# A change to a kernel

A Trainium2 kernel in Tile for eight cores. Each change is traced through the code before it is run; then its result is given, and at the end why.

## The inputs

From the reference program:

~~~python
D_MODEL = 1024
BATCH = 1
SEQ = 512
DEPTH = 1
DEC_BATCH = 1
DEC_SEQ = 1024
PAST_LEN = 128
N_FOURIER_GROUPS = 4
FOURIER_GROUP_DIM = 128
FOURIER_WIDTH = N_FOURIER_GROUPS * FOURIER_GROUP_DIM
N_RET_HEADS = 8
RET_QK_DIM = 64
RET_V_DIM = 128
RET_QK_WIDTH = N_RET_HEADS * RET_QK_DIM
RET_V_WIDTH = N_RET_HEADS * RET_V_DIM
CHUNK = 128
ROPE_THETA = 10000.0
D_FF = 2816
CONV_WIDTH = 3
NORM_EPS = 1e-6
GN_EPS = 1e-5
IN_SPLITS = [FOURIER_WIDTH, RET_QK_WIDTH, RET_QK_WIDTH, RET_V_WIDTH, RET_V_WIDTH, D_MODEL, D_MODEL]
IN_WIDTH = sum(IN_SPLITS)
kernel_name = "hybrid_fnet_retention_convglu_encoder"
_drawn_inputs = setup_float32
def setup_float32(seed: int = 0) -> dict:
    key = jax.random.key(0)
    ks = jax.random.split(key, 16)
    f32 = jnp.float32
    gamma0 = 1.0 - 2.0 ** (-5.0 - np.arange(N_RET_HEADS, dtype=np.float32))
    logit0 = jnp.asarray(np.log(gamma0 / (1.0 - gamma0)).astype(np.float32))
    decay_logit = logit0[None, None, :] + 0.05 * jax.random.normal(ks[7], (DEPTH, 2, N_RET_HEADS), f32)
    return {
        "x_prompt": jax.random.normal(ks[0], (BATCH, SEQ, D_MODEL), f32),
        "x_sample": jax.random.normal(ks[1], (DEC_BATCH, DEC_SEQ, D_MODEL), f32),
        "norm1_g": 1.0 + 0.02 * jax.random.normal(ks[2], (DEPTH, D_MODEL), f32),
        "w_in": jax.random.normal(ks[3], (DEPTH, D_MODEL, IN_WIDTH), f32) * D_MODEL ** -0.5,
        "w_four_proj": jax.random.normal(ks[4], (DEPTH, FOURIER_WIDTH, D_MODEL), f32) * FOURIER_WIDTH ** -0.5,
        "w_ret_proj": jax.random.normal(ks[5], (DEPTH, RET_V_WIDTH, D_MODEL), f32) * RET_V_WIDTH ** -0.5,
        "w_out": jax.random.normal(ks[6], (DEPTH, D_MODEL, D_MODEL), f32) * D_MODEL ** -0.5,
        "ret_decay_logit": decay_logit,
        "norm2_g": 1.0 + 0.02 * jax.random.normal(ks[8], (DEPTH, D_MODEL), f32),
        "w_up": jax.random.normal(ks[9], (DEPTH, D_MODEL, 2 * D_FF), f32) * D_MODEL ** -0.5,
        "conv_w": jax.random.normal(ks[10], (DEPTH, CONV_WIDTH, D_FF), f32) * CONV_WIDTH ** -0.5,
        "conv_b": 0.01 * jax.random.normal(ks[11], (DEPTH, D_FF), f32),
        "w_down": jax.random.normal(ks[12], (DEPTH, D_FF, D_MODEL), f32) * D_FF ** -0.5,
        "final_norm_g": 1.0 + 0.02 * jax.random.normal(ks[13], (D_MODEL,), f32),
    }
def setup_float32(seed=0):
    import zlib
    import numpy as np
    out = dict(_drawn_inputs(seed))
    spreads = {}
    factors = {'norm1_g': 3.409, 'norm2_g': 4.077, 'conv_b': 23.395, 'final_norm_g': 7.509}
    for name, (base, spread) in spreads.items():
        noise = np.random.default_rng([zlib.crc32(name.encode()), seed]).standard_normal(out[name].shape)
        drawn = base * np.exp(spread * noise) if base else spread * noise
        out[name] = __import__('jax').numpy.asarray(drawn.astype(out[name].dtype))
    for name, factor in factors.items():
        out[name] = (out[name] * factor).astype(out[name].dtype)
    return out
def setup_inputs():
    return {k: jnp.asarray(v).astype(jnp.bfloat16) for k, v in setup_float32(0).items()}
~~~

## The kernel

This version passes the check below. Lines that stand in the diff are not repeated here, as marked.

~~~python
import math
import ml_dtypes
import numpy as np
import concourse.bass as bass
import concourse.tile as tile
from concourse import mybir
from concourse.libnrt import (
    PhysicalAddress,
    get_dma_mask_from_physical,
    logical_to_physical_core_id,
)
BF = mybir.dt.bfloat16
F32 = mybir.dt.float32
I32 = mybir.dt.int32
AF = mybir.ActivationFunctionType
OP = mybir.AluOpType
AX = mybir.AxisListType
NCOL = 1542
PB = 2
SB = 516
def input_shard_spec():
    return {"ret_decay_logit": (None, None, ("core_a", "core_b", "hbm"))}
def _tables():
    t = {}
# ... lines 25 to 33 stand in the diff
        tab = np.stack([np.cos(a), -np.sin(a)], 0).reshape(2, k, 128, n)
        return tab.transpose(2, 0, 1, 3).astype(ml_dtypes.bfloat16)
    t["fs"] = seq(512)
    t["fp"] = seq(256)
    p1 = 2 * np.pi * np.arange(512) / 1024
    p2 = 2 * np.pi * np.arange(256) / 512
    tw = np.concatenate(
        [np.cos(p1).reshape(4, 128), np.cos(p2).reshape(2, 128), np.sin(p1).reshape(4, 128), np.sin(p2).reshape(2, 128)], 0
    )
    t["tw"] = tw.T.astype(np.float32)
    a = 2 * np.pi * ((np.arange(128)[:, None] * np.arange(128)[None, :]) % 128) / 128
    cc, ss = np.cos(a) / math.sqrt(128), np.sin(a) / math.sqrt(128)
    t["ch"] = np.concatenate(
        [cc[:, :64], ss[:, :64], cc[:, 64:], ss[:, 64:]], 1
    ).astype(ml_dtypes.bfloat16)
    j = np.arange(128)[:, None].astype(np.float64)
    i = np.arange(128)[None, :].astype(np.float64)
    eq = np.where(j < 64, i + 1, 128 - i)
    pos = np.concatenate([eq, np.maximum(i - j, 0), np.maximum(j - i, 0), 127 - j, j, t.pop("tw")], 1)
    t["pos"] = pos.astype(np.float32)
    t["pair"] = (np.equal.outer(np.arange(128) % 64, np.arange(128) % 64) / 1024).astype(np.float32)
    t["id"] = np.eye(128).astype(ml_dtypes.bfloat16)
    return t
def _a2a_masks(src_phys, dst_phys):
    taken = 0
    out = {}
    order = sorted(range(8), key=lambda r: bin(get_dma_mask_from_physical(src_phys, dst_phys[r])).count("1"))
    for r in order:
        free = get_dma_mask_from_physical(src_phys, dst_phys[r]) & ~taken
        es = [e for e in range(16) if free >> e & 1][:2]
        assert len(es) == 2
        m = sum(1 << e for e in es)
        taken |= m
        out[r] = m
    return out
def kernel(tc: tile.TileContext, ins: dict, outs: list) -> None:
    nc = tc.nc
    tabs = {k: nc.inline_tensor(v, name="tab_" + k) for k, v in _tables().items()}
    x_p, x_s = ins["x_prompt"], ins["x_sample"]
    w_in = ins["w_in"]
    pid = nc.partition_id()
    with (
        tc.sbuf_pool(name="big", bufs=1) as big,
        tc.psum_pool(name="ps", bufs=1) as ps,
    ):
        A1, A2, BB, CC = 0, 49408, 49408 + 90112, 49408 + 90112 + 49152
        cnt = [0]
        def at(off, shape, dt, name):
            return big.tile(shape, dt, name=name, offset=off)
        class Bump:
            def __init__(self, off, end):
                self.off, self.end = off, end
            def __call__(self, shape, dt, name):
                n = int(np.prod(shape[1:])) * mybir.dt.size(dt)
                n = (n + 31) // 32 * 32
                t = at(self.off, shape, dt, name)
                self.off += n
                assert self.off <= self.end, (name, self.off, self.end)
                return t
        def mm(shape=(128, 512)):
            cnt[0] += 1
            return ps.tile(list(shape), F32, name=f"mm{cnt[0]}", tag="mm", bufs=5)
        def tr():
            cnt[0] += 1
            return ps.tile([128, 8, 128], BF, name=f"tr{cnt[0]}", tag="tr", bufs=3)
        c = Bump(CC, CC + 24128)
        ident = c([128, 128], BF, "ident")
        ones = c([128, 128], BF, "ones")
        vecs = c([128, 128], F32, "vecs")
        xo = c([128, 8, 196], BF, "xo")
        uo = c([128, 8, 196], BF, "uo")
        sgr = c([128, 8, 196], BF, "sgr")
        ta = c([128, 8, 196], BF, "ta")
# ... lines 107 to 115 stand in the diff
        a = Bump(A2, A2 + 90112)
        o_raw = a.off
        wf = a([128, 8, 128], BF, "wf")
        wqk = a([128, 8, 128], BF, "wqk")
        wv = a([128, 8, 128], BF, "wv")
        qq = at(o_raw, [128, 12, 128], BF, "qq")
        zk = at(o_raw + 3072, [128, 12, 128], BF, "zk")
        o_t = a.off
        wfT = a([128, 8, 128], BF, "wfT")
# ... lines 125 to 143 stand in the diff
        proj = a([128, 12, 384], BF, "proj")
        qkT = a([128, 3, 8, 128], BF, "qkT")
        qfbT = a([128, 12, 128], BF, "qfbT")
        sT = a([128, 12, 128], BF, "sT")
        S = a([128, 12, 128], F32, "S")
        Sb = a([128, 12, 128], BF, "Sb")
        o_osq = a.off
        osq = [a([128, 4, 128], BF, f"osq{i}") for i in range(2)]
        sqs = at(o_osq, [128, 1024], BF, "sqs")
        rtok = [a([128, 4, 128], BF, f"rtok{i}") for i in range(2)]
        ybuf = a([64, NCOL], BF, "ybuf")
        rbuf = a([128, NCOL], BF, "rbuf")
        wg = [at(BB + 8192 * i, [128, 8, 512], BF, f"wg{i}") for i in range(6)]
        wfour = at(A1 + 24672, [128, 4, 1024], BF, "wfour")
        wret = at(A1 + 24672 + 8192, [128, 8, 1024], BF, "wret")
        wout = at(A1, [128, 8, 1024], BF, "wout")
        sc = nc.scalar
        sy = nc.sync
# ... lines 162 to 168 stand in the diff
            gp.memset(rbuf[:, lo:hi], 0.0)
# ... lines 170 to 175 stand in the diff
        sc.dma_start(out=wf[:], in_=w_k[:, :, bass.ds((pid // 2) * 128, 128)])
        sc.dma_start(out=wqk[:, :, 0:64], in_=w_k[:, :, bass.ds(pid * 64 + 512, 64)])
# ... lines 178 to 183 stand in the diff
        for i in range(3, 5):
            sy.dma_start(out=xt[i][:], in_=x_s[0, 128 * i : 128 * (i + 1), :])
        sy.dma_start(out=pos[:], in_=tabs["pos"][:, :])
        for i in range(5, 8):
            sy.dma_start(out=xt[i][:], in_=x_s[0, 128 * i : 128 * (i + 1), :])
        sy.dma_start(out=rope[:], in_=tabs["rope"][:, :, :])
        for i in range(4):
            sy.dma_start(out=xt[8 + i][:], in_=x_p[0, 128 * i : 128 * (i + 1), :])
        sy.dma_start(out=wg[0][:], in_=w_k[:, :, 2560:3072])
        sy.dma_start(out=fsT[:], in_=tabs["fs"][:, :, :, :])
        sy.dma_start(out=wg[1][:], in_=w_k[:, :, 3072:3584])
        sy.dma_start(out=fpT[:], in_=tabs["fp"][:, :, :, :])
        sy.dma_start(out=vrows[8:16, :], in_=ins["norm2_g"][0].rearrange("(k p) -> k p", p=128))
        sy.dma_start(out=vrows[16:82, :], in_=ins["conv_w"][0].flatten().rearrange("(k p) -> k p", p=128))
# ... lines 198 to 206 stand in the diff
            y0 = ti.bitcast(F32)
            src = y0
            for _ in range(2):
                ve.tensor_tensor(out=t, in0=src, in1=src, op=OP.mult)
                ve.scalar_tensor_tensor(out=t, in0=t, scalar=-0.5, in1=v, op0=OP.mult, op1=OP.mult)
                ve.scalar_tensor_tensor(out=y, in0=t, scalar=1.5, in1=src, op0=OP.add, op1=OP.mult)
                src = y
        g1 = vecs[:, 104:112]
        g2 = vecs[:, 8:16]
        lgx = small[:, 0:2]
        lab = small[:, 2:4]
        lg = small[:, 4:6]
        lgq = small[:, 6:7]
        kd = small[:, 7:9]
        g128 = small[:, 9:10]
        ve.tensor_copy(out=lgx, in_=lgb[:])
        ve.tensor_scalar(out=lab, in0=lgx, scalar1=-1.0, scalar2=None, op0=OP.mult)
        ve.tensor_tensor(out=lab, in0=lab, in1=lgx, op=OP.min)
        sc.activation(out=lab, in_=lab, func=AF.Exp)
        sc.activation(out=lab, in_=lab, func=AF.Ln, bias=1.0)
        ve.scalar_tensor_tensor(out=lg, in0=lgx, scalar=0.0, in1=lab, op0=OP.min, op1=OP.subtract)
        ve.tensor_copy(out=lgq[0:64], in_=lg[0:64, 0:1])
        ve.tensor_copy(out=lgq[64:128], in_=lg[64:128, 1:2])
        sc.activation(out=g128, in_=lgq, func=AF.Exp, scale=128.0)
        def decay():
            sc.activation(out=qdec[:], in_=pos[:, 0:128], func=AF.Exp, scale=lgq)
            ve.tensor_scalar(out=dtm[:], in0=pos[:, 128:256], scalar1=lg[:, 0:1], scalar2=None, op0=OP.mult)
            ve.scalar_tensor_tensor(
                out=dtm[:], in0=pos[:, 256:384], scalar=lg[:, 1:2], in1=dtm[:], op0=OP.mult, op1=OP.add
            )
            sc.activation(out=dmat[:], in_=dtm[:], func=AF.Exp)
# ... lines 238 to 243 stand in the diff
            ve.tensor_copy(out=g1, in_=vp[:, 0, 0:8])
            wp = tr()
            for k in range(8):
                pe.transpose(wp[:, k, :], wf[:, k, :], ident[:])
            ve.tensor_copy(out=wfT[:], in_=wp[:])
            for half in range(2):
                wm = mm()
                for k in range(4):
                    pe.matmul(
                        wm[:, 128 * k : 128 * (k + 1)], lhsT=wfT[:, 4 * half + k, :], rhs=chn[:], start=True, stop=True
                    )
                ve.tensor_tensor(
                    out=wall[:, 4 * half : 4 * half + 4, 0:128],
                    in0=wm[:].rearrange("p (k n) -> p k n", k=4),
# ... lines 258 to 281 stand in the diff
            for k in range(8):
                pe.transpose(p[:, k, :], xt[t][:, 128 * k : 128 * (k + 1)], ident[:])
            sc.activation(out=sqs[:], in_=xt[t][:], func=AF.Square, accum_out=ssq[:, t : t + 1])
            ve.tensor_copy(out=xT[:, :, coff[t] : coff[t] + 128], in_=p[:])
        def rst(lo, hi):
            ve.tensor_scalar(
                out=ssq[:, lo:hi], in0=ssq[:, lo:hi], scalar1=1.0 / 1024, scalar2=1e-6, op0=OP.mult, op1=OP.add
            )
            q0, q1 = next(scr), next(scr)
            newton(rstd[:, lo:hi], ssq[:, lo:hi], small[:, q0 : q0 + 4], small[:, q1 : q1 + 4].bitcast(I32))
        def project(t):
            p = mm()
            for k in range(8):
                pe.matmul(
                    p[:, 0:384], lhsT=xT[:, k, coff[t] : coff[t] + 128], rhs=wall[:, k, :], start=k == 0, stop=k == 7
                )
            sc.activation(out=proj[:, t, :], in_=p[:, 0:384], func=AF.Copy, scale=rstd[:, t : t + 1])
        rcnt = [0]
# ... lines 300 to 320 stand in the diff
            for i in range(4):
                pe.transpose(p[:, i, :], qq[:, t0 + i, :], ident[:])
            for i in range(4):
                pe.transpose(p[:, 4 + i, :], zk[:, t0 + i, :], ident[:])
            g = t0 // 4
            sc.activation(out=qkT[:, g, :, :], in_=p[:], func=AF.Copy)
            ve.tensor_tensor(
                out=qfbT[:, t0 : t0 + 4, :], in0=qkT[:, g, 0:4, :],
                in1=qdec[:].unsqueeze(1).to_broadcast([128, 4, 128]), op=OP.mult,
            )
            s = mm()
            for i in range(4):
                pe.matmul(s[:, 128 * i : 128 * (i + 1)], lhsT=qkT[:, g, 4 + i, :], rhs=qkT[:, g, i, :], start=True, stop=True)
            ve.tensor_tensor(
                out=sT[:, t0 : t0 + 4, :], in0=s[:].rearrange("p (t n) -> p t n", t=4),
                in1=dmat[:].unsqueeze(1).to_broadcast([128, 4, 128]), op=OP.mult,
            )
        def ret_states(t0, n):
            kvs = []
# ... lines 340 to 360 stand in the diff
            ocnt[0] += 1
            o = mm()
            for i in range(4):
                t = t0 + i
                sl = o[:, 128 * i : 128 * (i + 1)]
# ... lines 366 to 375 stand in the diff
            p = tr()
            for i in range(4):
                pe.transpose(p[:, i, :], rtok[u][:, i, :], ident[:])
            sc.activation(
                out=rbuf[:, coff[t0] : coff[t0] + 512], in_=p[:, 0:4, :].rearrange("p t n -> p (t n)"), func=AF.Copy, scale=0.5
            )
        def fourier(t0, n, tab, l0, s0):
            h = n // 2
            f0 = proj[:, t0 : t0 + h, 0:128]
            f1 = proj[:, t0 + h : t0 + n, 0:128]
            lc, ls = lhsC[:, l0 : l0 + h, :], lhsS[:, l0 : l0 + h, :]
            ve.tensor_tensor(out=lc[:, :, 0:64], in0=f0[:, :, 0:64], in1=f1[:, :, 0:64], op=OP.add)
            ve.tensor_tensor(out=ls[:, :, 0:64], in0=f0[:, :, 64:128], in1=f1[:, :, 64:128], op=OP.add)
            o, m1, m2 = (ftm[:, i, 0:h, :] for i in range(3))
            gp.tensor_tensor(out=o, in0=f0, in1=f1, op=OP.subtract)
            ve.tensor_tensor(out=m1, in0=o, in1=tw[:, l0 : l0 + h].unsqueeze(2).to_broadcast([128, h, 128]), op=OP.mult)
            ve.tensor_tensor(out=m2, in0=o, in1=tw[:, 6 + l0 : 6 + l0 + h].unsqueeze(2).to_broadcast([128, h, 128]), op=OP.mult)
            ve.tensor_tensor(out=lc[:, :, 64:128], in0=m1[:, :, 0:64], in1=m2[:, :, 64:128], op=OP.subtract)
            ve.tensor_tensor(out=ls[:, :, 64:128], in0=m2[:, :, 0:64], in1=m1[:, :, 64:128], op=OP.add)
            p = mm()
            N = 64 * n
            for k in range(h):
                pe.matmul(p[:, 0:N], lhsT=lc[:, k, :], rhs=tab[:, 0, k, :], start=k == 0, stop=False)
                pe.matmul(p[:, 0:N], lhsT=ls[:, k, :], rhs=tab[:, 1, k, :], start=False, stop=k == h - 1)
# ... lines 400 to 420 stand in the diff
        for t in range(2, 4):
            xpose(t)
        rst(0, 4)
        gp.memset(zk[:, :, 0:64], 0.0)
        for t in range(4, 8):
            xpose(t)
            project(t - 4)
        rst(4, 8)
        decay()
        ropes(0, 0)
        for t in range(8, 12):
# ... lines 432 to 440 stand in the diff
        ret_scores(4)
        ret_states(0, 8)
        ropes(8, 0)
        fourier(0, 8, fsT, 0, SB)
# ... lines 445 to 451 stand in the diff
        ret_out(8)
        with tc.collective(replica_groups=[list(range(8))], shared_outs=[yrecv[:], rrecv[:]], sems=1) as cc:
            for arm in tc.SwitchCoreId([mybir.EngineType.Pool], n=256):
                h = arm.logical % 8
                base = arm.logical - h
                phys = [logical_to_physical_core_id(base + r, node_id_4=arm.node_id_4, trn_type="TRN2") for r in range(8)]
                masks = _a2a_masks(arm.pa.phys, phys)
                trs = []
                for r in range(8):
                    pa = PhysicalAddress.from_phys(phys[r])
                    def dst(ap):
                        return bass.Dst(ap, rid=pa.rid, pnc=pa.pnc, write_sem=cc.sems[0].sem)
                    hp = 64 * (h % 2)
                    ps0, ss0 = PB - 1 + 64 * r, SB - 1 + 128 * r
                    trs.append(
                        bass.RemoteDMATransfer(
                            dma_engine_mask=masks[r],
                            pieces=[
                                ([ybuf[:, ps0 : ps0 + 66]], [dst(yrecv[hp : hp + 64, h // 2, 0:66])]),
                                ([ybuf[:, ss0 : ss0 + 130]], [dst(yrecv[hp : hp + 64, h // 2, 66:196])]),
                                ([rbuf[:, ps0 : ps0 + 66]], [dst(rrecv[:, h, 0:66])]),
                                ([rbuf[:, ss0 : ss0 + 130]], [dst(rrecv[:, h, 66:196])]),
                            ],
                            alu_op=bass.HOSTGEN_ALU_COPY,
# ... lines 476 to 482 stand in the diff
                mt = m + e
                for k in range(8):
                    pe.matmul(
                        p[:, 196 * e : 196 * (e + 1)], lhsT=wg[mt // 4][:, k, 128 * (mt % 4) : 128 * (mt % 4 + 1)],
                        rhs=uo[:, k, :], start=k == 0, stop=k == 7,
                    )
            dst_t = (sgr, ta, tb)[m // 8]
            j = m % 8
            p3 = p[:, 0:392].rearrange("p (e n) -> p e n", e=2)
            sc.activation(out=dst_t[:, j : j + 2, :], in_=p3, func=AF.Tanh, scale=0.5)
            if m < 8:
                ve.scalar_tensor_tensor(
                    out=sgr[:, j : j + 2, :], in0=sgr[:, j : j + 2, :], scalar=1.0, in1=p3, op0=OP.add, op1=OP.mult
# ... lines 496 to 501 stand in the diff
        for k in range(0, 8, 4):
            ve.tensor_tensor(out=rrecv[:, k : k + 4, :], in0=rrecv[:, k : k + 4, :], in1=sgr[:, k : k + 4, :], op=OP.mult)
        for m in range(8):
            p = mm()
            for k in range(4):
                pe.matmul(p[:, 0:196], lhsT=wfour[:, k, 128 * m : 128 * (m + 1)], rhs=yrecv[:, k, :], start=k == 0, stop=k == 3)
            for k in range(8):
                pe.matmul(p[:, 196:392], lhsT=wret[:, k, 128 * m : 128 * (m + 1)], rhs=rrecv[:, k, :], start=k == 0, stop=k == 7)
            ve.scalar_tensor_tensor(out=ta[:, m, :], in0=ta[:, m, :], scalar=1.0, in1=p[:, 0:196], op0=OP.add, op1=OP.mult)
            ve.scalar_tensor_tensor(out=tb[:, m, :], in0=tb[:, m, :], scalar=1.0, in1=p[:, 196:392], op0=OP.add, op1=OP.mult)
            ve.tensor_tensor(out=ta[:, m, :], in0=ta[:, m, :], in1=tb[:, m, :], op=OP.add)
        x2 = xo
        for m in range(8):
            p = mm()
            for k in range(8):
                pe.matmul(p[:, 0:196], lhsT=wout[:, k, 128 * m : 128 * (m + 1)], rhs=ta[:, k, :], start=k == 0, stop=k == 7)
            ve.scalar_tensor_tensor(out=x2[:, m, :], in0=p[:, 0:196], scalar=0.5, in1=xo[:, m, :], op0=OP.mult, op1=OP.add)
            sc.activation(out=uo[:, m, :], in_=x2[:, m, :], func=AF.Copy, scale=g2[:, m : m + 1])
            sc.activation(out=tb[:, m, :], in_=x2[:, m, :], func=AF.Square)
        wu = []
        wu_k = ins["w_up"][0].rearrange("(k p) n -> p k n", p=128)
# ... lines 523 to 530 stand in the diff
        for i in range(11):
            d = at(A1 + 4096 * i, [128, 2, 1024], BF, f"wd{i}")
            wd.append(d)
        for i in (6, 7, 8, 9, 10, 0, 1, 2, 3, 4, 5):
            sy.dma_start(out=wd[i][:], in_=wd_k[:, 2 * i : 2 * i + 2, :])
        fg = ins["final_norm_g"].rearrange("(h n) -> h n", h=2)
        for h in range(2):
            sy.dma_start(out=fing[64 * h : 64 * h + 64, :], in_=fg[h : h + 1, :].to_broadcast([64, 512]))
        sy.dma_start(out=pair[:], in_=tabs["pair"][:, :])
        outb = [b([128, 512], BF, f"outb{i}") for i in range(3)]
        fsq = b([128, 512], BF, "fsq")
        hgs = [b([128, 196], BF, f"hg{i}") for i in range(3)]
# ... lines 543 to 552 stand in the diff
            p = mm()
            for k in range(8):
                pe.matmul(p[:, 0:196], lhsT=g[:, k, cs], rhs=uo[:, k, :], start=k == 0, stop=k == 7)
            for k in range(8):
                pe.matmul(p[:, 196:392], lhsT=v[:, k, cs], rhs=uo[:, k, :], start=k == 0, stop=k == 7)
            return p
        def up_post(i, p):
            hg, hc, ge = hgs[i % 3], hcs[i % 3], ges[i % 3]
            def cw(j):
                return vecs[:, 16 + 22 * j + i : 17 + 22 * j + i]
            ve.tensor_tensor(out=hg[:], in0=p[:, 0:196], in1=r2, op=OP.mult)
            sc.activation(out=hc[:], in_=hg[:, 1:195], func=AF.Identity, scale=cw(1), bias=vecs[:, 82 + i : 83 + i])
            ve.scalar_tensor_tensor(out=hc[:], in0=hg[:, 0:194], scalar=cw(0), in1=hc[:], op0=OP.mult, op1=OP.add)
            ve.scalar_tensor_tensor(out=hc[:], in0=hg[:, 2:196], scalar=cw(2), in1=hc[:], op0=OP.mult, op1=OP.add)
            sc.activation(out=ge[:], in_=hc[:], func=AF.Gelu)
# ... lines 568 to 585 stand in the diff
                        p[64 * hf : 64 * hf + 64, 128 * m : 128 * (m + 1)], lhsT=x2[:, 4 * hf + m, h0 + 1 : h0 + 65],
                        rhs=ident[:], start=m == 0, stop=False,
                    )
            for i in range(22):
                for hf in range(2):
                    pe.matmul(
# ... lines 592 to 597 stand in the diff
            pe.matmul(q[:, 0:1], lhsT=pair[:], rhs=f[0], start=True, stop=True)
            ve.tensor_scalar(out=f[1], in0=q[:, 0:1], scalar1=1e-6, scalar2=None, op0=OP.add)
            newton(f[2], f[1], f[3], f[4].bitcast(I32))
            ve.scalar_tensor_tensor(out=ob[:], in0=p[:], scalar=f[2], in1=fing[:], op0=OP.mult, op1=OP.mult)
            rv = recv[bi]
            with tc.collective(
                replica_groups=[list(range(8))], shared_outs=[rv[:]], sems=1, alternate_barrier_sems=True
            ) as cc:
                for arm in tc.SwitchCoreId([mybir.EngineType.Pool], n=256):
                    r = arm.logical % 8
                    base = arm.logical - r
                    phys = [
                        logical_to_physical_core_id(base + q, node_id_4=arm.node_id_4, trn_type="TRN2") for q in range(8)
                    ]
                    pa = PhysicalAddress.from_phys(phys[0])
                    d = bass.Dst(rv[:, r, :], rid=pa.rid, pnc=pa.pnc, write_sem=cc.sems[0].sem)
                    cc.remote_dma_fused(
                        [
                            bass.RemoteDMATransfer(
                                dma_engine_mask=get_dma_mask_from_physical(arm.pa.phys, phys[0]),
                                srcs=[ob[:]], dsts=[d], alu_op=bass.HOSTGEN_ALU_COPY,
                            )
                        ]
# ... lines 621 to 633 stand in the diff
~~~

## The check

Each version is built for the chip and then run in the instruction-level simulator with its race detector on. The run must end, and the outputs must be finite and agree with the reference within bounds. A version can fail by a data race, a semaphore race, a deadlock, NaN or inf, wrong values, a read of memory that it has not written, or a refusal by the build. The simulator fills memory that was never written with NaN and refuses most reads of bytes that still belong to an earlier tile. Tile gives a tile its slot at its first write; tiles of one tag take their slots in the order in which the code first writes them, while other ready work may be reordered; a deadlock over slots is found when the kernel is built.

## Change 1, to the kernel above

~~~diff
--- before.py
+++ after.py
@@ -25,9 +25,8 @@
     inv = 10000.0 ** (-np.arange(0, 64, 2, dtype=np.float64) / 64)
     ang = np.arange(1024)[:, None] * inv[None, :]
     c, s = np.cos(ang), np.sin(ang)
-    cq, sq = c / 8, s / 8
-    rope = np.concatenate([cq, cq, c, c, -sq, sq, -s, s], axis=1)
-    t["rope"] = rope.reshape(8, 128, 256).transpose(1, 0, 2).astype(ml_dtypes.bfloat16)
+    rope = np.concatenate([c, -s, s], axis=1)
+    t["rope"] = rope.reshape(8, 128, 96).transpose(1, 0, 2).astype(ml_dtypes.bfloat16)
     def seq(n):
         a = 2 * np.pi * ((np.arange(n)[:, None] * np.arange(n)[None, :]) % n) / n
         k = n // 128
@@ -107,9 +106,10 @@
         tb = c([128, 8, 196], BF, "tb")
         yrecv = c([128, 4, 196], BF, "yrecv")
         rrecv = c([128, 8, 196], BF, "rrecv")
-        fing = c([128, 512], BF, "fing")
-        small = c([128, 128], F32, "small")
-        pair = c([128, 128], F32, "pair")
+        small = c([128, 144], F32, "small")
+        identf = c([128, 128], F32, "identf")
+        onesf = c([128, 128], F32, "onesf")
+        dg = c([128, 196], F32, "dg")
         lgb = c([128, 2], BF, "lgb")
         xT = at(A1, [128, 8, NCOL], BF, "xT")
         xt = [at(A1 + 24672 + 2048 * i, [128, 1024], BF, f"xt{i}") for i in range(12)]
@@ -125,19 +125,19 @@
         vrows = a([128, 128], BF, "vrows")
         vrows1 = a([128, 128], BF, "vrows1")
         chn = a([128, 128], BF, "chn")
-        kfb = a([128, 12, 128], BF, "kfb")
+        kf0 = a([128, 12, 128], BF, "kf0")
+        kb0 = a([128, 12, 128], BF, "kb0")
         wall = a([128, 8, 384], BF, "wall")
         fsT = a([128, 2, 4, 512], BF, "fsT")
         fpT = a([128, 2, 2, 256], BF, "fpT")
         lhsC = a([128, 6, 128], BF, "lhsC")
         lhsS = a([128, 6, 128], BF, "lhsS")
         ftm = a([128, 3, 4, 128], BF, "ftm")
-        rope = a([128, 8, 256], BF, "rope")
+        rope = a([128, 8, 96], BF, "rope")
         rtmp = [a([128, 4, 128], BF, f"rtmp{i}") for i in range(4)]
         pos = a([128, 398], F32, "pos")
         tw = pos[:, 386:398]
-        own_r = a([128, 3, 196], F32, "own_r")
-        own_i = a([128, 196], F32, "own_i")
+        rob = a([128, 196], BF, "rob")
         dtm = a([128, 128], F32, "dtm")
         qdec = a([128, 128], BF, "qdec")
         dmat = a([128, 128], BF, "dmat")
@@ -162,7 +162,10 @@
         ve = nc.vector
         gp = nc.gpsimd
         pe = nc.tensor
-        gp.memset(S[:], 0.0)
+        gp.memset(S[:, 0, :], 0.0)
+        gp.memset(S[:, 8, :], 0.0)
+        gp.memset(kf0[:, :, 64:128], 0.0)
+        gp.memset(kb0[:, :, 0:64], 0.0)
         for lo, hi in ((0, 2), (514, 516), (1540, 1542)):
             gp.memset(xT[:, :, lo:hi], 0.0)
             gp.memset(ybuf[:, lo:hi], 0.0)
@@ -170,6 +173,7 @@
         w_k = w_in[0].rearrange("(k p) n -> p k n", p=128)
         ve.memset(vrows1[:], 0.0)
         ve.memset(ones[:], 1.0)
+        gp.memset(onesf[:], 1.0)
         ve.memset(vrows[:], 0.0)
         sc.dma_start(out=vrows1[0:8, :], in_=ins["norm1_g"][0].rearrange("(k p) -> k p", p=128))
         sc.dma_start(out=lgb[:], in_=ins["ret_decay_logit"][0].rearrange("a b -> b a").to_broadcast([128, 2]))
@@ -178,6 +182,7 @@
         sc.dma_start(out=wqk[:, :, 64:128], in_=w_k[:, :, bass.ds(pid * 64 + 1024, 64)])
         sc.dma_start(out=wv[:], in_=w_k[:, :, bass.ds(pid * 128 + 1536, 128)])
         sy.dma_start(out=ident[:], in_=tabs["id"][:, :])
+        ve.tensor_copy(out=identf[:], in_=ident[:])
         for i in range(3):
             sy.dma_start(out=xt[i][:], in_=x_s[0, 128 * i : 128 * (i + 1), :])
         sy.dma_start(out=chn[:], in_=tabs["ch"][:, bass.ds((pid % 2) * 128, 128)])
@@ -198,9 +203,10 @@
         sy.dma_start(out=vrows[82:104, :], in_=ins["conv_b"][0].rearrange("(k p) -> k p", p=128))
         for i in range(2, 6):
             sy.dma_start(out=wg[i][:], in_=w_k[:, :, 2560 + 512 * i : 2560 + 512 * (i + 1)])
-        sy.dma_start(out=wfour[:], in_=ins["w_four_proj"][0].rearrange("(k p) n -> p k n", p=128))
-        sy.dma_start(out=wret[:], in_=ins["w_ret_proj"][0].rearrange("(k p) n -> p k n", p=128))
-        sy.dma_start(out=wout[:], in_=ins["w_out"][0].rearrange("(k p) n -> p k n", p=128))
+        for w, nm, n in ((wfour, "w_four_proj", 4), (wret, "w_ret_proj", 8), (wout, "w_out", 8)):
+            src = ins[nm][0].rearrange("(k p) n -> p k n", p=128)
+            for k in range(0, n, 2):
+                sy.dma_start(out=w[:, k : k + 2, :], in_=src[:, k : k + 2, :])
         ncount = [0]
         def newton(y, v, t, ti):
             ve.tensor_scalar(out=ti, in0=v.bitcast(I32), scalar1=-0.5, scalar2=float(0x5F3759DF), op0=OP.mult, op1=OP.add)
@@ -238,6 +244,7 @@
             sc.activation(out=kd[:, 0:1], in_=pos[:, 384:385], func=AF.Exp, scale=lg[:, 0:1])
             sc.activation(out=kd[:, 1:2], in_=pos[:, 385:386], func=AF.Exp, scale=lg[:, 1:2])
         vmean = small[:, 16:24]
+        g1s = vecs[:, 112:120]
         def wall_prep():
             vp = tr()
             pe.transpose(vp[:, 0, :], vrows1[:], ident[:])
@@ -258,24 +265,32 @@
                     in1=g1[:, 4 * half : 4 * half + 4].unsqueeze(2).to_broadcast([128, 4, 128]),
                     op=OP.mult,
                 )
-            for k in range(8):
-                ve.tensor_scalar(
-                    out=wall[:, k, 128:256], in0=wqk[:, k, :], scalar1=g1[:, k : k + 1], scalar2=None, op0=OP.mult
+            for a, f in ((0, 0.125), (64, 1.0)):
+                gp.tensor_scalar(out=g1s, in0=g1, scalar1=f, scalar2=None, op0=OP.mult)
+                gp.tensor_tensor(
+                    out=wall[:, :, 128 + a : 192 + a], in0=wqk[:, :, a : a + 64],
+                    in1=g1s.unsqueeze(2).to_broadcast([128, 8, 64]), op=OP.mult,
                 )
             ve.tensor_reduce(out=vmean, in_=wv[:], axis=AX.X, op=OP.add)
-            ve.tensor_scalar(out=vmean, in0=vmean, scalar1=1.0 / 128, scalar2=None, op0=OP.mult)
-            for k in range(8):
-                ve.tensor_scalar(
-                    out=wall[:, k, 256:384], in0=wv[:, k, :], scalar1=vmean[:, k : k + 1], scalar2=g1[:, k : k + 1],
-                    op0=OP.subtract, op1=OP.mult,
-                )
+            ve.scalar_tensor_tensor(out=vmean, in0=vmean, scalar=-1.0 / 128, in1=g1, op0=OP.mult, op1=OP.mult)
+            for k in range(8):
+                if k % 2:
+                    sc.activation(
+                        out=wall[:, k, 256:384], in_=wv[:, k, :], func=AF.Identity, scale=g1[:, k : k + 1],
+                        bias=vmean[:, k : k + 1],
+                    )
+                else:
+                    ve.tensor_scalar(
+                        out=wall[:, k, 256:384], in0=wv[:, k, :], scalar1=g1[:, k : k + 1], scalar2=vmean[:, k : k + 1],
+                        op0=OP.mult, op1=OP.add,
+                    )
         def vecs_prep():
             vp = tr()
             pe.transpose(vp[:, 0, :], vrows[:], ident[:])
             ve.tensor_copy(out=vecs[:, 0:104], in_=vp[:, 0, 0:104])
         ssq = small[:, 24:36]
         rstd = small[:, 36:48]
-        scr = iter(range(56, 128, 4))
+        scr = iter(range(48, 120, 4))
         coff = [SB + 128 * i for i in range(8)] + [PB + 128 * i for i in range(4)]
         def xpose(t):
             p = tr()
@@ -300,21 +315,25 @@
         def ropes(t0, c0):
             a_, b_ = rtmp[2 * (rcnt[0] % 2)], rtmp[2 * (rcnt[0] % 2) + 1]
             rcnt[0] += 1
-            src = proj[:, t0 : t0 + 4, 128:256]
-            ve.tensor_tensor(out=a_[:], in0=src, in1=rope[:, c0 : c0 + 4, 0:128], op=OP.mult)
-            s5 = proj[:, t0 : t0 + 4, 128:256].rearrange("p t (a h d) -> p t a h d", a=2, h=2)
-            r5 = rope[:, c0 : c0 + 4, 128:256].rearrange("p t (a h d) -> p t a h d", a=2, h=2)
-            b5 = b_[:].rearrange("p t (a h d) -> p t a h d", a=2, h=2)
+            src = proj[:, t0 : t0 + 4, 128:256].rearrange("p t (b d) -> p t b d", b=4)
+            ve.tensor_tensor(
+                out=a_[:].rearrange("p t (b d) -> p t b d", b=4), in0=src,
+                in1=rope[:, c0 : c0 + 4, 0:32].unsqueeze(2).to_broadcast([128, 4, 4, 32]), op=OP.mult,
+            )
+            b4 = b_[:].rearrange("p t (b d) -> p t b d", b=4)
             for h in range(2):
-                ve.tensor_tensor(out=b5[:, :, :, h, :], in0=s5[:, :, :, 1 - h, :], in1=r5[:, :, :, h, :], op=OP.mult)
+                ve.tensor_tensor(
+                    out=b4[:, :, h::2, :], in0=src[:, :, 1 - h :: 2, :],
+                    in1=rope[:, c0 : c0 + 4, 32 + 32 * h : 64 + 32 * h].unsqueeze(2).to_broadcast([128, 4, 2, 32]), op=OP.mult,
+                )
             ve.tensor_tensor(out=qq[:, t0 : t0 + 4, 0:64], in0=a_[:, :, 0:64], in1=b_[:, :, 0:64], op=OP.add)
             ve.tensor_tensor(out=qq[:, t0 : t0 + 4, 64:128], in0=a_[:, :, 0:64], in1=b_[:, :, 0:64], op=OP.add)
             ve.tensor_tensor(out=zk[:, t0 : t0 + 4, 64:128], in0=a_[:, :, 64:128], in1=b_[:, :, 64:128], op=OP.add)
             gp.tensor_scalar(
-                out=kfb[:, t0 : t0 + 4, 0:64], in0=zk[:, t0 : t0 + 4, 64:128], scalar1=kd[:, 0:1], scalar2=None, op0=OP.mult
+                out=kf0[:, t0 : t0 + 4, 0:64], in0=zk[:, t0 : t0 + 4, 64:128], scalar1=kd[:, 0:1], scalar2=None, op0=OP.mult
             )
             gp.tensor_scalar(
-                out=kfb[:, t0 : t0 + 4, 64:128], in0=zk[:, t0 : t0 + 4, 64:128], scalar1=kd[:, 1:2], scalar2=None, op0=OP.mult
+                out=kb0[:, t0 : t0 + 4, 64:128], in0=zk[:, t0 : t0 + 4, 64:128], scalar1=kd[:, 1:2], scalar2=None, op0=OP.mult
             )
         def ret_scores(t0):
             p = tr()
@@ -340,21 +359,20 @@
             for g in range(n // 4):
                 p = mm()
                 for i in range(4):
-                    t = t0 + 4 * g + i
-                    pe.matmul(p[:, 128 * i : 128 * (i + 1)], lhsT=kfb[:, t, :], rhs=proj[:, t, 256:384], start=True, stop=True)
+                    t, u = t0 + 4 * g + i, t0 + n - 1 - (4 * g + i)
+                    if 4 * g + i == n - 1:
+                        break
+                    sl = p[:, 128 * i : 128 * (i + 1)]
+                    pe.matmul(sl, lhsT=kf0[:, t, :], rhs=proj[:, t, 256:384], start=True, stop=False)
+                    pe.matmul(sl, lhsT=kb0[:, u, :], rhs=proj[:, u, 256:384], start=False, stop=True)
                 kvs.append(p)
-            def kv(i, lo):
-                return kvs[i // 4][lo : lo + 64, 128 * (i % 4) : 128 * (i % 4 + 1)]
             for i in range(n - 1):
                 ve.scalar_tensor_tensor(
-                    out=S[0:64, t0 + i + 1, :], in0=S[0:64, t0 + i, :], scalar=g128[0:64], in1=kv(i, 0), op0=OP.mult, op1=OP.add
+                    out=S[:, t0 + i + 1, :], in0=S[:, t0 + i, :], scalar=g128,
+                    in1=kvs[i // 4][:, 128 * (i % 4) : 128 * (i % 4 + 1)], op0=OP.mult, op1=OP.add,
                 )
-                b = n - 1 - i
-                ve.scalar_tensor_tensor(
-                    out=S[64:128, t0 + b - 1, :], in0=S[64:128, t0 + b, :], scalar=g128[64:128], in1=kv(b, 64),
-                    op0=OP.mult, op1=OP.add,
-                )
-            sc.activation(out=Sb[:, t0 : t0 + n, :], in_=S[:, t0 : t0 + n, :], func=AF.Copy)
+            sc.activation(out=Sb[0:64, t0 : t0 + n, :], in_=S[0:64, t0 : t0 + n, :], func=AF.Copy)
+            sc.activation(out=Sb[64:128, t0 : t0 + n, :], in_=S[64:128, t0 : t0 + n, :][:, ::-1, :], func=AF.Copy)
         ocnt = [0]
         def ret_out(t0):
             u = ocnt[0] % 2
@@ -366,10 +384,10 @@
                 pe.matmul(sl, lhsT=sT[:, t, :], rhs=proj[:, t, 256:384], start=True, stop=False)
                 pe.matmul(sl, lhsT=qfbT[:, t, :], rhs=Sb[:, t, :], start=False, stop=True)
             o3 = o[:].rearrange("p (t n) -> p t n", t=4)
-            sc.activation(out=osq[u][:], in_=o3, func=AF.Square)
             qs = [next(scr) for _ in range(4)]
             v, r, n0, n1 = (small[:, q : q + 4] for q in qs)
-            ve.tensor_reduce(out=v, in_=osq[u][:], axis=AX.X, op=OP.add)
+            for i in range(4):
+                sc.activation(out=osq[u][:, i, :], in_=o3[:, i, :], func=AF.Square, accum_out=v[:, i : i + 1])
             ve.tensor_scalar(out=v, in0=v, scalar1=1.0 / 128, scalar2=1e-5, op0=OP.mult, op1=OP.add)
             newton(r, v, n0, n1.bitcast(I32))
             ve.tensor_tensor(out=rtok[u][:], in0=o3, in1=r.unsqueeze(2).to_broadcast([128, 4, 128]), op=OP.mult)
@@ -400,21 +418,35 @@
             yv = ybuf[:, s0 : s0 + 2 * N].rearrange("p (m two) -> p m two", two=2)
             scale = 1.0 / math.sqrt(2 * N)
             sc.activation(out=yv[:, :, 0], in_=p[0:64, 0:N], func=AF.Copy, scale=scale)
-            ve.tensor_scalar(out=yv[:, :, 1], in0=p[64:128, 0:N], scalar1=scale, scalar2=None, op0=OP.mult)
+            sc.activation(out=yv[:, :, 1], in_=p[64:128, 0:N], func=AF.Copy, scale=scale)
         xosq = tb
-        def rsq_cols(v_ps):
-            v, t, y = own_r[:, 0, :], own_r[:, 1, :], own_r[:, 2, :]
-            ve.tensor_scalar(out=v, in0=v_ps, scalar1=1.0 / 1024, scalar2=1e-6, op0=OP.mult, op1=OP.add)
-            newton(y, v, t, own_i[:].bitcast(I32))
-            return y
+        def tok_rstd(sq, y, v, n0, n1):
+            q = mm()
+            for e, (lo, hi) in enumerate(((0, 128), (128, 196))):
+                for k in range(8):
+                    pe.matmul(q[0 : hi - lo, e : e + 1], lhsT=sq[:, k, lo:hi], rhs=ones[:, 0:1], start=k == 0, stop=k == 7)
+            ve.tensor_scalar(out=v[:, 0:1], in0=q[:, 0:1], scalar1=1.0 / 1024, scalar2=1e-6, op0=OP.mult, op1=OP.add)
+            ve.tensor_scalar(out=v[0:68, 1:2], in0=q[0:68, 1:2], scalar1=1.0 / 1024, scalar2=1e-6, op0=OP.mult, op1=OP.add)
+            newton(y, v, n0, n1.bitcast(I32))
+        def bcast(y, diag):
+            ve.tensor_scalar(out=diag[:, 0:128], in0=identf[:], scalar1=y[:, 0:1], scalar2=None, op0=OP.mult)
+            ve.tensor_scalar(out=diag[0:68, 128:196], in0=identf[0:68, 0:68], scalar1=y[0:68, 1:2], scalar2=None, op0=OP.mult)
+            q = mm()
+            pe.matmul(q[:, 0:128], lhsT=onesf[:], rhs=diag[:, 0:128], start=True, stop=True)
+            pe.matmul(q[:, 128:196], lhsT=onesf[0:68, :], rhs=diag[0:68, 128:196], start=True, stop=True)
+            return q
+        def own_pre():
+            ve.tensor_copy(out=xo[:, :, 0:66], in_=xT[:, :, bass.ds(pid * 64 + PB - 1, 66)])
+            ve.tensor_copy(out=xo[:, :, 66:196], in_=xT[:, :, bass.ds(pid * 128 + SB - 1, 130)])
+            gp.tensor_tensor(out=xosq[:], in0=xo[:], in1=xo[:], op=OP.mult)
+            gp.tensor_tensor(out=uo[:], in0=xo[:], in1=g1.unsqueeze(2).to_broadcast([128, 8, 196]), op=OP.mult)
         def own_uo():
-            gp.tensor_tensor(out=xosq[:], in0=xo[:], in1=xo[:], op=OP.mult)
-            vo = mm()
-            for k in range(8):
-                pe.matmul(vo[:, 0:196], lhsT=ones[:], rhs=xosq[:, k, :], start=k == 0, stop=k == 7)
-            ro = rsq_cols(vo[:, 0:196])
-            gp.tensor_tensor(out=uo[:], in0=xo[:], in1=g1.unsqueeze(2).to_broadcast([128, 8, 196]), op=OP.mult)
-            gp.tensor_tensor(out=uo[:], in0=uo[:], in1=ro.unsqueeze(1).to_broadcast([128, 8, 196]), op=OP.mult)
+            y, v, n0, n1 = (small[:, 120 + 2 * i : 122 + 2 * i] for i in range(4))
+            ve.memset(v, 1.0)
+            tok_rstd(xosq, y, v, n0, n1)
+            q = bcast(y, dg)
+            sc.activation(out=rob[:], in_=q[:, 0:196], func=AF.Copy)
+            gp.tensor_tensor(out=uo[:], in0=uo[:], in1=rob[:].unsqueeze(1).to_broadcast([128, 8, 196]), op=OP.mult)
         for t in range(2):
             xpose(t)
         wall_prep()
@@ -432,9 +464,9 @@
             xpose(t)
             project(t - 4)
         rst(8, 12)
-        ve.tensor_copy(out=xo[:, :, 0:66], in_=xT[:, :, bass.ds(pid * 64 + PB - 1, 66)])
-        ve.tensor_copy(out=xo[:, :, 66:196], in_=xT[:, :, bass.ds(pid * 128 + SB - 1, 130)])
+        own_pre()
         ret_scores(0)
+        own_uo()
         ropes(4, 4)
         for t in range(8, 12):
             project(t)
@@ -445,7 +477,6 @@
         ret_scores(8)
         ret_states(8, 4)
         vecs_prep()
-        own_uo()
         ret_out(0)
         ret_out(4)
         fourier(8, 4, fpT, 4, PB)
@@ -476,7 +507,7 @@
                         )
                     )
                 cc.remote_dma_fused(trs)
-            cc.wait_inc(cc.sems[0], 16, acquire=[yrecv[:], rrecv[:]])
+            cc.wait_inc(cc.sems[0], 16, acquire=[yrecv[:], rrecv[:]], expected_ns=6000)
         for m in range(0, 24, 2):
             p = mm()
             for e in range(2):
@@ -496,6 +527,8 @@
                 )
         b = Bump(BB, BB + 49152)
         hT = b([128, 22, 194], BF, "hT")
+        fing = b([128, 512], BF, "fing")
+        pair = b([128, 128], F32, "pair")
         recv = [b([128, 8, 512], BF, f"recv{i}") for i in range(3)]
         for i in range(3):
             gp.memset(recv[i][:], 0.0)
@@ -523,8 +556,10 @@
         for i in range(11):
             g = at(A2 + 8192 * i, [128, 8, 256], BF, f"wug{i}")
             v = at(A2 + 8192 * i + 4096, [128, 8, 256], BF, f"wuv{i}")
-            sy.dma_start(out=g[:], in_=wu_k[:, :, 256 * i : 256 * (i + 1)])
-            sy.dma_start(out=v[:], in_=wu_k[:, :, 2816 + 256 * i : 2816 + 256 * (i + 1)])
+            for k in (0, 4):
+                sy.dma_start(out=g[:, k : k + 4, :], in_=wu_k[:, k : k + 4, 256 * i : 256 * (i + 1)])
+            for k in (0, 4):
+                sy.dma_start(out=v[:, k : k + 4, :], in_=wu_k[:, k : k + 4, 2816 + 256 * i : 2816 + 256 * (i + 1)])
             wu.append((g, v))
         wd = []
         wd_k = ins["w_down"][0].rearrange("(k p) n -> p k n", p=128)
@@ -543,10 +578,9 @@
         hcs = [b([128, 194], BF, f"hc{i}") for i in range(3)]
         ges = [b([128, 194], BF, f"ge{i}") for i in range(3)]
         fsm = b([128, 32], F32, "fsm")
-        r2s = b([128, 3, 196], F32, "r2s")
-        r2i = b([128, 196], F32, "r2i")
+        r2s = b([128, 196], F32, "r2s")
         r2b = b([128, 196], BF, "r2b")
-        r2 = r2s[:, 2, :]
+        r2 = r2s[:]
         def up_mm(i):
             g, v = wu[i // 2]
             cs = slice(128 * (i % 2), 128 * (i % 2) + 128)
@@ -568,18 +602,19 @@
             gp.tensor_tensor(out=ge[:], in0=ge[:], in1=r2b[:, 1:195], op=OP.mult)
             ve.tensor_tensor(out=hT[:, i, :], in0=ge[:], in1=p[:, 197:391], op=OP.mult)
         p0 = up_mm(0)
-        vn = mm()
-        for m in range(8):
-            pe.matmul(vn[:, 0:196], lhsT=ones[:], rhs=tb[:, m, :], start=m == 0, stop=m == 7)
-        ve.tensor_scalar(out=r2s[:, 0, :], in0=vn[:, 0:196], scalar1=1.0 / 1024, scalar2=1e-6, op0=OP.mult, op1=OP.add)
-        newton(r2, r2s[:, 0, :], r2s[:, 1, :], r2i[:].bitcast(I32))
+        f = [fsm[:, 24 + 2 * i : 26 + 2 * i] for i in range(4)]
+        ve.memset(f[1], 1.0)
+        tok_rstd(tb, f[0], f[1], f[2], f[3])
+        p1 = up_mm(1)
+        rq = bcast(f[0], dg)
+        ve.tensor_copy(out=r2, in_=rq[:, 0:196])
         ve.tensor_copy(out=r2b[:], in_=r2)
         up_post(0, p0)
-        for i in range(1, 22):
+        up_post(1, p1)
+        for i in range(2, 22):
             up_post(i, up_mm(i))
-        def down(bi, h0):
+        def down_mm(bi, h0):
             p = mm()
-            ob = outb[bi]
             for m in range(4):
                 for hf in range(2):
                     pe.matmul(
@@ -592,6 +627,9 @@
                         p[64 * hf : 64 * hf + 64, :], lhsT=hT[:, i, h0 : h0 + 64],
                         rhs=wd[i // 2][:, i % 2, 512 * hf : 512 * (hf + 1)], start=False, stop=i == 21,
                     )
+            return p
+        def down_post(bi, p):
+            ob = outb[bi]
             f = [fsm[:, 8 * bi + q : 8 * bi + q + 1] for q in range(6)]
             sc.activation(out=fsq[:], in_=p[:], func=AF.Square, accum_out=f[0])
             q = mm()
@@ -621,13 +659,16 @@
                     )
                     if r == 0:
                         tot = sum(bin(get_dma_mask_from_physical(q, phys[0])).count("1") for q in phys)
-                        cc.wait_inc(cc.sems[0], tot, acquire=[rv[:]])
+                        cc.wait_inc(cc.sems[0], tot, acquire=[rv[:]], expected_ns=4000)
             if bi == 0:
                 ov = outs[0][0].rearrange("(r t) (h c) -> h t r c", t=64, h=2)
             else:
                 ov = outs[1][0].rearrange("(r e t) (h c) -> e h t r c", t=64, e=2, h=2)[bi - 1]
             for h, eng in ((0, sy), (1, sc)):
                 eng.dma_start(out=ov[h], in_=rv[64 * h : 64 * h + 64, :, :])
-        down(0, 0)
-        down(1, 66)
-        down(2, 130)
+        pa0 = down_mm(0, 0)
+        pa1 = down_mm(1, 66)
+        down_post(0, pa0)
+        pa2 = down_mm(2, 130)
+        down_post(1, pa1)
+        down_post(2, pa2)
~~~

### Trace

1. The hunks in order.
 - The rope table shrinks from 256 to 96 columns and loses its factor 1/8.
 - `c` drops `fing` and `pair`, widens `small` to 144, and adds `identf`, `onesf`, `dg`.
 - `a` replaces `kfb` by `kf0`/`kb0`, shrinks `rope`, and swaps `own_r`/`own_i` for `rob`.
 - `S` is zeroed only at indices 0 and 8. Half of `kf0` and half of `kb0` are zeroed. `onesf` and `identf` are filled.
 - The loads of `wfour`, `wret`, `wout`, `wug`, `wuv` are cut into pieces.
 - `wall_prep` folds 1/8 into q and moves work to gpsimd and scalar; `scr` starts at 48.
 - `ropes`, `ret_states`, the square sums of `ret_out` and the second copy of `fourier` change.
 - `tok_rstd` and `bcast` replace the ones-matrix sum. `own_pre` is new, and `own_uo` moves earlier.
 - `fing` and `pair` move to `b`; `r2s` shrinks; `down` splits in two; `wait_inc` gains `expected_ns`.

2. Space in `c`, since the limit is near: 256+256+512 = 1024; five 3136 tiles give 16704; `yrecv` 18272; `rrecv` 21408; `small` 576 gives 21984; `identf` 22496; `onesf` 23008; `dg` (784 padded to 800) 23808; `lgb` 23840. The limit is 24128, so it fits. In `a`: +3072 −2560 −3168 +416 is a net loss. In `b`: 8544+1024+512+24576+3072+1024+3·1248+128+800+416 = 43840 of 49152.

3. Scratch columns. `iter(range(48, 120, 4))` yields 18 values. Three `rst` calls take 6 and three `ret_out` calls take 12, exactly 18, ending at column 119. `rstd` ends at 47 and `own_uo` uses 120 to 127. In `fsm`, `down_post` reaches 8·2+5 = 21 and the new list uses 24 to 31. Nothing collides. `g1s` is `vecs[:, 112:120]`, while `vecs_prep` writes only 0:104 and `g1` is 104:112.

4. Does `wall_prep` keep its values? For (0, 0.125), columns 128:192 get q weights times g1/8; for (64, 1.0), columns 192:256 get k weights times g1. That replaces `cq, sq`. `vmean` becomes −sum/128·g1, and wall is wv·g1 + vmean, which equals (wv − mean)·g1. Odd k run on scalar with `scale` and `bias` as [128,1] float32, even k on vector. The second write of `g1s` follows a gpsimd read of it, in the same columns and partitions, and Tile tracks that hazard. gpsimd touches only SBUF here. `zk` lies over `wqk` and `wv`, but `gp.memset(zk...)` is written after every read in `wall_prep`.

5. Rope. Four blocks of 32 hold q0, q1, k0, k1. `a_` multiplies all by cos. For h=0 output blocks 0 and 2 take source blocks 1 and 3 times columns 32:64, −sin. For h=1 blocks 1 and 3 take 0 and 2 times 64:96, +sin. The old table held −s then s for the same halves, so this agrees. Shapes are [128,4,4,32] and [128,4,2,32] on both sides.

6. States, n=8. Trip i=0: t=0, u=7, `kf0[0]` with start and `kb0[7]` without. The zero halves mean rows 0:64 receive only forward and rows 64:128 only backward. Middle i=3: t=3, u=4. In the second group i reaches 2 (4+2=6: t=6, u=1) and breaks at 7. The scan reads `kvs[i // 4]` for i=0..6, all written. For n=4 it breaks at 3 and the scan stops at 2. Index j of the lower half holds the state of tile n−1−j: old `S[b-1] = g·S[b] + kv(b)` with b = 7−i matches S[i+1]. Then `[:, ::-1, :]` on partitions 64:128 restores tile order into `Sb`. `S` starts at 0 and 8 only; all else is written before the copy.

7. Does one slice's `start=True` break another in the same bank? The Trainium skill's PSUM page says the first matmul of a group clears written bits over the whole bank in the 32-partition quadrants it writes, not the data. Each pair closes before the next slice starts, and matmuls land in issue order, so no open sum is hit. Could the `kb0[7]` matmul be issued late? The calls follow `ropes(4, 4)`, and `ret_out` already pairs a late second matmul the same way, in one PSUM tile. The printed lines show no reordering within a pair.

8. `kf0` and `kb0` halves: written by the initial memsets for all 12 tiles and by `ropes` for the others, before `ret_states` reads them. No part is unwritten.

9. `tok_rstd`. e=0 writes q[0:128, 0:1] over eight matmuls, e=1 writes q[0:68, 1:2]. The e=1 start clears bits only after e=0 is complete. The reads are `q[:, 0:1]` and `q[0:68, 1:2]`, both written. Rows 68:128 of v's second column would be unwritten, but `ve.memset(v, 1.0)` and `ve.memset(f[1], 1.0)` fill them, so `newton` sees no NaN.

10. `bcast`. `dg[:, 0:128]` is a diagonal of y; `dg[0:68, 128:196]` likewise, and the second matmul contracts only partitions 0:68, so the unwritten rows of `dg` there are never read. Ones transposed times the diagonal gives y[n] on every partition. Two groups sit in separate columns of one bank, neither accumulating. Both operands are float32. Reuse of `dg` at the second norm is a tracked write after read.

11. `own_uo` precision: `rob` rounds the factor to bf16, about 0.2 percent per token, small beside bf16 activations. `own_pre` reads `xT` after all twelve `xpose` calls and `g1` after `wall_prep`; `uo` holds x·g1 when multiplied by `rob`.

12. `ret_out`: four `accum_out` columns of `v` replace the reduce, all four written before the vector read. `osq` over `sqs` is first written after the last `xpose`. `fourier`: scalar reads p[64:128] and writes partitions 0:64 of `ybuf`. Vector did that shift before; for a scalar shift the Trainium skill does not say it is barred, and both starts are quadrant boundaries.

13. Slots of "mm", five. Up phase: p0, q, p1, rq are four. Down: pa0, pa1, q0, pa2, q1; each post reads its own tile and q, so the sixth request finds a slot once q0 or pa0 is released, whose readers precede it. No cycle. `fing` and `pair` now wait for the `wg` tiles under them, whose readers are the gate matmuls, which need neither. Both arrive by DMA before `down_post` names them.

14. Split loads: `range(0, n, 2)` covers 4, 8 and 8 rows, and k in (0, 4) covers 8, so every byte lands. `expected_ns` leaves counts 16 and `tot` alone.

15. Weighing: no certain fault appears. The riskiest new access is the reversed read of `S`, closed by the index match in step 6 with indices 0 and 8 zeroed. Next is the partial second column, closed by the memset to 1.0. The remaining doubt is whether the builder takes the negative step and the scalar partition shift. The forecast is a pass.

Verdict before the run: it passes the check (chance of passing: 82 in 100).

### Result

The version passed the check.

## Why change 1 passed

A near version read memory that it had not written, or went out of bounds:

~~~text
concourse.bass_interp.WorkerFailure: Worker process crashed during simulation: 1 (exit code 1), 2 (exit code 1), 3 (exit code 1), 4 (exit code 1), 5 (exit code 1), 6 (exit code 1), 7 (exit code 1), 8 (exit code 1)
Worker 1 raised RuntimeError: Attempt to read data for sbuf tensor ident_107 (id: 6) accessed memory that's uninitialized
(The other workers' errors are in this exception's `raised`, and on stderr.)
~~~

From that version to this one:

~~~diff
--- before.py
+++ after.py
@@ -175,5 +175,4 @@
         ve.memset(ones[:], 1.0)
         gp.memset(onesf[:], 1.0)
-        ve.tensor_copy(out=identf[:], in_=ident[:])
         ve.memset(vrows[:], 0.0)
         sc.dma_start(out=vrows1[0:8, :], in_=ins["norm1_g"][0].rearrange("(k p) -> k p", p=128))
@@ -184,4 +183,5 @@
         sc.dma_start(out=wv[:], in_=w_k[:, :, bass.ds(pid * 128 + 1536, 128)])
         sy.dma_start(out=ident[:], in_=tabs["id"][:, :])
+        ve.tensor_copy(out=identf[:], in_=ident[:])
         for i in range(3):
             sy.dma_start(out=xt[i][:], in_=x_s[0, 128 * i : 128 * (i + 1), :])
~~~

The easiest place to break is the new `identf`, the float32 identity from which `bcast` builds both diagonals. Its only source is `ve.tensor_copy(out=identf[:], in_=ident[:])`, and the only printed writer of `ident` is `sy.dma_start(out=ident[:], in_=tabs["id"][:, :])`. Here the copy is written directly after that load, so Tile records a read after a write and vector waits for the DMA.

The near version differs only in the place of that one copy: it stood among the early memsets, before the load. There no earlier write exists to wait for, and the load becomes a later write. The run stopped with `sbuf tensor ident_107` read while uninitialized. The message names the tile, not the reader; but the copy reads that tile, it is the one line that moved, and moving it behind the load ended the fault, so the copy is the reader. The rule comes from the check and the message: most reads of memory not yet written are refused, as this copy's was. That Tile takes a read's dependencies from the writes before it in program order is borne out by the two runs.

The rest holds too. `ve.memset(v, 1.0)` and `ve.memset(f[1], 1.0)` fill the rows that `tok_rstd` leaves; `diag[0:68, 128:196]` bounds the second contraction; `[:, ::-1, :]` restores tile order from `S`, seeded at 0 and 8. What a chip would do with the near version is not run.

The trace in hindsight. The sums recount: `c` ends at 23840 of 24128, `b` at 43840 of 49152, `scr` gives 18 values for 6 plus 12 uses. Steps 6, 9 and 10 carried the pass: the reversed state index, the memset to 1.0 and the bounded contraction are the right lines.

The trace left a gap: step 1 says only that `identf` is filled, and no step asks whether `ident` has been loaded before the copy, which is what the near version got wrong. Step 15 therefore ranked the reversed read of `S` as riskiest. Step 7 closed the pairing partly on existing code. The result settles step 15's doubts for build and simulator: the negative step and the scalar partition shift were accepted.

To carry over. When a change adds a constant tile copied from a loaded one, check that the copy stands after the load in program order, because Tile gives a read no wait on a write that is written later.
